# A change to a kernel

A Trainium2 kernel in raw Bass. Each change is traced through the code before it is run; then its result is given, and at the end why.

## The inputs

From the reference program:

~~~python
D_MODEL = 1024
BATCH = 1
SEQ = 512
DEPTH = 1
HEAD_DIM = 64
SB_HEADS = 8
SA_HEADS = 8
SA_KV_HEADS = 2
IDX_HEADS = 8
IDX_DIM = 32
TOPK_MAX = 256
Q_BLOCK = 128
D_FF = 4 * D_MODEL
EPS = 1e-6
SB_W = SB_HEADS * HEAD_DIM
SA_QW = SA_HEADS * HEAD_DIM
SA_KVW = SA_KV_HEADS * HEAD_DIM
IDX_QW = IDX_HEADS * IDX_DIM
SPLIT_SIZES = (SB_W, SB_W, SB_W, SA_QW, SA_KVW, SA_KVW, IDX_QW, IDX_DIM, IDX_HEADS, D_MODEL, D_MODEL)
PROJ_W = SB_W * 3 + SA_QW + 2 * SA_KVW + IDX_QW + IDX_DIM + IDX_HEADS + 2 * D_MODEL
kernel_name = "hybrid_stickbreak_dsa_gated_block"
_drawn_inputs = setup_inputs
def setup_inputs(seed: int = 0) -> dict:
    key = jax.random.key(seed)
    ks = jax.random.split(key, 16)
    L = DEPTH
    def nrm(k, shape, fan_in):
        return jax.random.normal(k, shape, jnp.float32) * (fan_in ** -0.5)
    def gain(k, shape):
        return 1.0 + 0.02 * jax.random.normal(k, shape, jnp.float32)
    return {
        "x": jax.random.normal(ks[0], (BATCH, SEQ, D_MODEL), jnp.float32),
        "norm_mix": gain(ks[1], (L, D_MODEL)),
        "w_in": nrm(ks[2], (L, D_MODEL, PROJ_W), D_MODEL),
        "q_norm_sb": gain(ks[3], (L, HEAD_DIM)),
        "k_norm_sb": gain(ks[4], (L, HEAD_DIM)),
        "q_norm_sa": gain(ks[5], (L, HEAD_DIM)),
        "k_norm_sa": gain(ks[6], (L, HEAD_DIM)),
        "w_branch_sb": nrm(ks[7], (L, SB_W, D_MODEL), SB_W),
        "w_branch_sa": nrm(ks[8], (L, SA_QW, D_MODEL), SA_QW),
        "w_out": nrm(ks[9], (L, D_MODEL, D_MODEL), D_MODEL),
        "norm_mlp": gain(ks[10], (L, D_MODEL)),
        "w_ff1": nrm(ks[11], (L, D_MODEL, D_FF), D_MODEL),
        "w_ff2": nrm(ks[12], (L, D_FF, D_MODEL), D_FF),
    }
def setup_inputs(seed=0):
    import zlib
    import numpy as np
    out = dict(_drawn_inputs(seed))
    spreads = {}
    factors = {'q_norm_sb': 8.0, 'k_norm_sb': 8.0, 'q_norm_sa': 8.0, 'k_norm_sa': 8.0, 'norm_mlp': 3.367}
    for name, (base, spread) in spreads.items():
        noise = np.random.default_rng([zlib.crc32(name.encode()), seed]).standard_normal(out[name].shape)
        drawn = base * np.exp(spread * noise) if base else spread * noise
        out[name] = __import__('jax').numpy.asarray(drawn.astype(out[name].dtype))
    for name, factor in factors.items():
        out[name] = (out[name] * factor).astype(out[name].dtype)
    return out
~~~

## The kernel

This version passes the check below. Parts that the changes do not touch are left out, as marked.

~~~python
from contextlib import ExitStack
import concourse.bass as bass
from concourse import mybir
ALU = mybir.AluOpType
ACT = mybir.ActivationFunctionType
AX = mybir.AxisListType
F32 = mybir.dt.float32
F32R = mybir.dt.float32r
I32 = mybir.dt.int32
BF16 = mybir.dt.bfloat16
P = 128
S = 512
D = 1024
FF = 4 * D
TB = S // P
KD = D // P
HD = 64
SBH = 8
SAH, SAKV = 8, 2
GQ = SAH // SAKV
IXH, IXD = 8, 32
TOPK = min(256, S // 4)
EPS = 1e-6
MASKED = -1e30
TAKEN = -3e38
C_QSB, C_KSB, C_VSB, C_QSA, C_KVI = 0, 512, 1024, 1536, 2048
C_KW = 2560
C_GATE = 2600
RAW, CUT, SLAB = 4, 2, 2048
GROUPS = [C_KVI, C_QSB, C_KSB, C_QSA, C_VSB]
KVI, QSB, KSB, QSA, VSB = range(5)
SL_PROJ = 0
SL_GATE = SL_PROJ + 2 * len(GROUPS)
SL_BR = SL_GATE + 8
SL_OUT = SL_BR + 4
SL_FF = SL_OUT + 4
FG = 4
SL_END = SL_FF + 8 * FG
ZCOL = [0, 512, 1024, 896]
ZW = 1280
WARM = (8, 27)
def block_kernel(nc, x, norm_mix, w_in, q_norm_sb, k_norm_sb, q_norm_sa, k_norm_sa,
                 w_branch_sb, w_branch_sa, w_out, norm_mlp, w_ff1, w_ff2, out):
    ctx = ExitStack()
    with ctx:
        def sb(name, shape, dt, where=ctx):
            return where.enter_context(nc.sbuf_tensor(name, shape, dt))
        def sem(name):
            return ctx.enter_context(nc.semaphore(name))
        raw = sb("raw", [P, RAW, SLAB], F32)
        cut_hi = sb("cut_hi", [P, CUT, SLAB], F32R)
        cut_lo = sb("cut_lo", [P, CUT, SLAB], F32R)
        a_hi = sb("a_hi", [P, KD, S], F32R)
        a_lo = sb("a_lo", [P, KD, S], F32R)
        gates = sb("gates", [P, 16, S], F32)
        qz_sb = sb("qz_sb", [P, SBH, S], F32)
        oT_sb = qz_sb[:, 0::2, :]
        qT_sa = sb("qT_sa", [P, 4, S], F32)
# ... lines 59 to 69 left out
        w_tok = sb("w_tok", [P, TB, IXH], F32)
# ... lines 71 to 86 left out
        lg = sb("lg", [P, 2, ZW], F32, early)
        sp_hi = sb("sp_hi", [P, ZW], F32R, early)
        sp_lo = sb("sp_lo", [P, ZW], F32R, early)
# ... lines 90 to 96 left out
        late.close()
        def slot(j, n=1):
            return gates[:, j:j + n, :].rearrange("p a b -> p (a b)")
        x_tok = gates[:, 0:8, :].rearrange("p (m a) b -> p m (a b)", m=TB)
        xres = x_tok
        SQ = 8
        def rows_t(u):
            return slot((10 if u < 8 else 12) + u % 2)
        xn2 = [slot(8, 2), slot(10, 2)]
        ff_sq, ff_relu = [slot(12), slot(13)], [slot(14), slot(15)]
        tok = [slot(0), slot(1)]
        qixT = [slot(3), slot(4)]
        kw_sb = slot(6)
        kz_ix = gates[:, 12:16, :]
        kw_raw = lg[:, 0, 0:320].rearrange("p (k c) -> p k c", k=KD)
        gain_rows = lg[0:20, 0, 384:512]
        kw_hi, kw_lo = (t[:, 0:320].rearrange("p (k c) -> p k c", k=KD) for t in (sp_hi, sp_lo))
        rel = [slot(7), slot(8)]
        MOFF = [0, 128, 384, 768]
        topmask = [topm[:, MOFF[b]:MOFF[b] + (b + 1) * P] for b in range(TB)]
        weights = [gates[:, a:a + 3, :].rearrange("p a b -> p (a b)")[:, 0:ZW] for a in (8, 11)]
        lg_flat = lg[:, :, :].rearrange("p a b -> p (a b)")
        sa_s = [lg_flat[:, j * S:(j + 1) * S] for j in range(4)]
        sa_bias = [qz_sb[:, 2 * j + 1, :] for j in range(4)]
        pT = [kv_sb[:, j].rearrange("p a b -> p (a b)").rearrange("p (g i r t) -> p g i r t", g=SAKV, i=4, r=2)
              for j in range(2)]
        ps = ctx.enter_context(nc.psum_tensor("ps", [P, 8 * S], F32))
        def bank(j, a=0, b=S):
            return ps[:, j * S + a:j * S + b]
# ... lines 126 to 135 left out
        nt_done, nt_gained, nt_hi, nt_cut = sem("nt_done"), sem("nt_gained"), sem("nt_hi"), sem("nt_cut")
        proj_done, sq_done, ss_done, hr_done = sem("proj_done"), sem("sq_done"), sem("ss_done"), sem("hr_done")
        proj_out, tr_done, tr_out = sem("proj_out"), sem("tr_done"), sem("tr_out")
        kix_done, kix_out, kix_rep, wT_done, w_ready = sem("kix_done"), sem("kix_out"), sem("kix_rep"), sem("wT_done"), sem("w_ready")
        rel_done, relu_done, score_done, causal_done, mask_ready, kix_zero, q_zero = sem("rel_done"), sem("relu_done"), sem("score_done"), sem("causal_done"), sem("mask_ready"), sem("kix_zero"), sem("q_zero")
        mask0 = sem("mask0")
        z_done, ln_done, sp_done, tri_done, a_done, av_done, osb_out = (sem(n) for n in (
            "z_done", "ln_done", "sp_done", "tri_done", "a_done", "av_done", "osb_out"))
# ... lines 144 to 153 left out
        def rows(w, r0, nk, c0, nc_):
            return w[r0:r0 + nk * P, c0:c0 + nc_].rearrange("(k p) c -> p k c", p=P)
# ... lines 156 to 178 left out
        def slab_arrived(i):
            n = sum(len(slab_source(j)) for j in range(i % RAW, i + 1, RAW))
            return raw_in[i % RAW], 16 * n
# ... lines 182 to 197 left out
        def cut_slot(i, part, k, nk):
            w = SLAB // nk
            slab = part[:, i % CUT, :]
            if i == SL_FF:
                slab = cut3_hi if part is cut_hi else cut3_lo
            return slab[:, k * w:(k + 1) * w]
        def act_cut(i, part=0, parts=1):
            if part == 0:
                nc.scalar.wait_ge(*slab_arrived(i))
                if i >= CUT and i != SL_FF:
                    nc.scalar.wait_ge(*slab_used(i - CUT))
            w = SLAB // parts
            cut = nc.scalar.activation(cut_slot(i, cut_hi, part, parts), raw[:, i % RAW, part * w:(part + 1) * w], ACT.Copy)
            if part == parts - 1:
                cut.then_inc(hi_done, 1)
        def dve_cut(i, part=0, parts=1):
            nc.vector.wait_ge(hi_done, i + 1)
            w = SLAB // parts
            cut = nc.vector.tensor_tensor(cut_slot(i, cut_lo, part, parts), raw[:, i % RAW, part * w:(part + 1) * w],
                                          cut_slot(i, cut_hi, part, parts).bitcast(F32), ALU.subtract)
            if part == parts - 1:
                cut.then_inc(lo_done, 1)
        def stationary_weights(i, k, nk, col, dst, rhs_hi, rhs_lo, start, stop):
            w_hi = cut_slot(i, cut_hi, k, nk)[:, col:col + P]
            w_lo = cut_slot(i, cut_lo, k, nk)[:, col:col + P]
            nc.tensor.matmul(dst, w_hi, rhs_hi, start=start, stop=False)
            nc.tensor.matmul(dst, w_hi, rhs_lo, start=False, stop=False)
            return nc.tensor.matmul(dst, w_lo, rhs_hi, start=False, stop=stop)
        def moving_weights(i, k, dst, l_hi, l_lo, start, stop):
            w_hi, w_lo = cut_slot(i, cut_hi, k, 4), cut_slot(i, cut_lo, k, 4)
            nc.tensor.matmul(dst, l_hi, w_hi, start=start, stop=False)
            nc.tensor.matmul(dst, l_hi, w_lo, start=False, stop=False)
            return nc.tensor.matmul(dst, l_lo, w_hi, start=False, stop=stop)
        def sa_head(n):
            r, g = divmod(n % 8, SAKV)
            return GQ * g + r
        block = ctx.enter_context(nc.Block())
        @block.sync
        def _(sp):
            def load(i):
                if i >= RAW:
                    sp.wait_ge(lo_done, i - RAW + 1)
                for p0, np_, nk, src in slab_source(i):
                    dst = raw[p0:p0 + np_, i % RAW, :].rearrange("p (k c) -> p k c", k=nk)
                    sp.dma_start(dst, src).then_inc(raw_in[i % RAW], 16)
            sp.dma_start(x_tok[:, 0, :], x_d[0:P, :]).then_inc(x_in[0], 16)
            sp.dma_start(gain_rows[0:8, :], norm_mix[0].rearrange("(a b) -> a b", b=P)).then_inc(gains_in, 16)
            sp.dma_start(gain_rows[8:16, :], norm_mlp[0].rearrange("(a b) -> a b", b=P)).then_inc(gains_in, 16)
            for j, g in enumerate((q_norm_sb, k_norm_sb, q_norm_sa, k_norm_sa)):
                sp.dma_start(gain_rows[16 + j:17 + j, :].rearrange("o (a b) -> o a b", b=HD),
                             g.unsqueeze(1).to_broadcast([1, 2, HD])).then_inc(gains_in, 16)
            load(0)
            sp.dma_start(x_tok[:, 1, :], x_d[P:2 * P, :]).then_inc(x_in[1], 16)
            load(1)
            for m in range(2, TB):
                sp.dma_start(x_tok[:, m, :], x_d[m * P:(m + 1) * P, :]).then_inc(x_in[m], 16)
            sp.dma_start(kw_raw, rows(win, 0, 8, C_KW, 40)).then_inc(kw_in, 16)
            for i in range(2, 6):
                load(i)
            sp.wait_ge(kix_zero, 1)
            sp.wait_ge(kix_out, 1)
            for q in range(4):
                sp.dma_start(kz_ix[32 * q:32 * q + 32, q, :], kw_sb[0:IXD, :]).then_inc(kix_rep, 16)
            for i in range(6, SL_OUT + 4):
                load(i)
            for m in range(TB):
                sp.wait_ge(mg_cut, 4 * (m // 2) + 4)
                sp.dma_start(xres[:, m, :], x_d[m * P:(m + 1) * P, :]).then_inc(x2_in[m], 16)
            for i in range(SL_OUT + 4, SL_END):
                load(i)
            for n in range(2):
                for m in range(TB):
                    sp.wait_ge(f2_out, 8 * (FG - 1) + 4 * n + m + 1)
                    sp.dma_start(out[0, m * P:(m + 1) * P, n * 512:(n + 1) * 512],
                                 xres[:, m, n * 512:(n + 1) * 512]).then_inc(y_out, 16)
            sp.wait_ge(y_out, 16 * 8)
        @block.gpsimd
        def _(pool):
            count = [0]
            def link(ins):
                count[0] += 1
                ins.then_inc(pool_self, 1)
                pool.wait_ge(pool_self, count[0])
# ... lines 281 to 291 left out
            def rows_rsqrt(m):
                pool.wait_ge(row_sq, m + 1)
                link(pool.tensor_scalar(row_ms[:, m:m + 1], row_ss[:, m:m + 1], 1.0 / D, EPS, ALU.mult, ALU.add))
                pool.tensor_tensor(row_r[:, m:m + 1], row_ms[:, m:m + 1], minus_half[:, 0:1],
                                   ALU.pow).then_inc(row_ready, 1)
# ... lines 297 to 299 left out
            for g in range(4):
                nh = 2 if g == KVI else 8
                for m in range(TB):
                    if g == KVI and m == 2:
                        pool.memset(kz_ix, 0.0).then_inc(kix_zero, 1)
                        pool.memset(kz_sa[:, :, :], 0.0).then_inc(q_zero, 1)
                    if g == QSB and m:
                        pool.wait_ge(score_done, 8 * m)
                        diag = topmask[m][:, m * P:(m + 1) * P]
                        pool.affine_select(out=diag, in_=diag, compare_op=ALU.is_ge, fill=MASKED, base=0,
                                           pattern=[[-1, P]], channel_multiplier=1).then_inc(causal_done, 1)
                    pool.wait_ge(ss_done, n_norm + 1)
                    j = n_norm % 2
# ... lines 313 to 316 left out
                if g == KVI:
                    pool.memset(qz_sb[:, :, :], 0.0).then_inc(q_zero, 1)
                if g == QSB:
                    link(pool.iota(dist_i, pattern=[[-1, S]], base=S - P, channel_multiplier=1))
# ... lines 321 to 325 left out
            for n in range(32):
# ... lines 327 to 330 left out
                if n % 8 == 0:
                    if b:
                        pool.wait_ge(mask_ready, b)
                    link(pool.tensor_scalar(bias, dist[:, (3 - b) * P:S], -0.5, None, ALU.mult))
                    pool.tensor_tensor(bias, bias, topmask[b], ALU.add).then_inc(bias_done, 1)
# ... lines 336 to 349 left out
        def _(act):
            A = nc.scalar.activation
            def norm_square(m, src, junk):
                A(junk, src, ACT.Square, accum_out=row_ss[:, m:m + 1]).then_inc(row_sq, 1)
            def norm_hi(u, dst):
                m, hf = divmod(u % 8, 2)
                act.wait_ge(nt_gained, u + 1)
                A(dst[:, 4 * hf:4 * hf + 4, m * P:(m + 1) * P],
                  rows_t(u).rearrange("p (a b) -> p a b", a=4), ACT.Copy).then_inc(nt_hi, 1)
# ... lines 359 to 377 left out
            for j in (16, 18):
                A(gain[:, j:j + 1], gain[:, j:j + 1], ACT.Copy, scale=HD ** -0.5).then_inc(gain_ready, 1)
            act.wait_ge(kw_in, 16)
            A(kw_hi, kw_raw, ACT.Copy).then_inc(kw_hi_done, 1)
            def square(n):
                g, m = divmod(n, TB)
                act.wait_ge(proj_done, n + 1)
                if n >= 1:
                    act.wait_ge(ss_done, n)
                w = P if g == KVI else S
                A(slot(2)[:, 0:w], bank(m, 0, w), ACT.Square).then_inc(sq_done, 1)
            def turned(n):
                g, m = divmod(n, TB)
                act.wait_ge(tr_done, n + 1)
                b, t = 4 + n % 2, slice(m * P, (m + 1) * P)
                if g == KVI:
                    for q in range(2):
                        p = slice(64 * q, 64 * q + 64)
                        A(kz_sa[p, q, t], bank(b, 0, P)[p, :], ACT.Copy, scale=gain[p, 19:20])
                    A(qixT[0][:, t], bank(b, P, 2 * P), ACT.Copy)
                    A(qixT[1][:, t], bank(b, 2 * P, 3 * P), ACT.Copy).then_inc(tr_out, 1)
                elif g == QSB:
                    for q in range(2):
                        p = slice(64 * q, 64 * q + 64)
                        ins = A(qz_sb[p, q::2, t], bank(b)[p, :].rearrange("p (a b) -> p a b", a=4), ACT.Copy,
                                scale=gain[p, 16:17])
                    ins.then_inc(tr_out, 1)
                else:
                    dst, gj = {KSB: (kT_sb, 17), QSA: (qT_sa, 18)}[g]
                    A(dst[:, :, t], bank(b).rearrange("p (a b) -> p a b", a=4), ACT.Copy,
                      scale=gain[:, gj:gj + 1]).then_inc(tr_out, 1)
            for g in range(5):
                if g == KVI:
                    for m in range(3):
                        square(m)
                else:
                    if g == QSB:
                        act.wait_ge(gain_ready, 3)
                        act.wait_ge(q_zero, 1)
                    if g == KSB:
                        act.wait_ge(q_zero, 2)
                    for m in range(TB):
                        turned(4 * (g - 1) + m)
                if g != QSB:
                    act_cut(2 * g + 2)
                if g == QSB:
                    act.wait_ge(wT_done, 1)
                    A(w_tok[:, :, :], bank(7, 0, TB * IXH).rearrange("p (a b) -> p a b", a=TB), ACT.Copy,
                      scale=IXH ** -0.5).then_inc(w_ready, 1)
                    for u in range(24):
                        w = (u // 8 + 2) * P
                        act.wait_ge(rel_done, u + 1)
                        if u >= 2:
                            act.wait_ge(score_done, u - 1)
                        A(rel[u % 2][:, 0:w], bank(6 + u % 2, 0, w), ACT.Relu, scale=IXD ** -0.5).then_inc(relu_done, 1)
                        if u == 1:
                            act_cut(2 * g + 2)
                        if u % 6 == 5 and u < 18:
                            square(4 * g + u // 6)
                if g < 4:
                    for m in range(3 if g in (KVI, QSB) else 0, TB):
                        square(4 * g + m)
                act_cut(2 * g + 3)
            def zset(h):
                return ps[:, 3 * (h % 2) * S:3 * (h % 2) * S + ZW]
            def log_part(h):
                act.wait_ge(z_done, h + 1)
                if h >= 2:
                    act.wait_ge(tri_done, h - 1)
                buf = lg[:, h % 2, :]
                A(buf, zset(h), ACT.Abs).then_inc(act_self, 1)
                act.wait_ge(act_self, 2 * h + 1)
                A(buf, buf, ACT.Exp, scale=-1.0).then_inc(act_self, 1)
                act.wait_ge(act_self, 2 * h + 2)
                A(buf, buf, ACT.Ln, bias=1.0).then_inc(ln_done, 1)
            def gate_out(f):
                act.wait_ge(gate_done, f + 1)
                A(gates[:, f, :], bank(7), ACT.Exp, scale=-1.0).then_inc(gate_exp, 1)
            glns = [0]
            def gate_sigmoid(f):
                act.wait_ge(gate_exp, f + 1)
                A(gates[:, f, :], gates[:, f, :], ACT.Ln, bias=1.0).then_inc(gate_ln, 1)
                glns[0] += 1
                act.wait_ge(gate_ln, glns[0])
                A(gates[:, f, :], gates[:, f, :], ACT.Exp, scale=-1.0).then_inc(gsb_ready if f < 8 else gsa_ready, 1)
            log_part(0)
            for h in range(SBH):
# ... lines 465 to 527 left out
            def ff1_hidden(c):
                act.wait_ge(f1_done, c + 1)
                A(ff_relu[c % 2], bank(6 + c % 2), ACT.Relu).then_inc(f1_relu, 1)
                act.wait_ge(f1_sq, c + 1)
                A(a_hi[:, c % KD, :], ff_sq[c % 2], ACT.Copy).then_inc(f1_hi, 1)
# ... lines 533 to 541 left out
        def _(dve):
            count = [0]
            def link(ins):
                count[0] += 1
                ins.then_inc(dve_self, 1)
                dve.wait_ge(dve_self, count[0])
            V = nc.vector
# ... lines 549 to 554 left out
            def norm_scale(m, dst, src):
                dve.wait_ge(row_ready, m + 1)
                V.tensor_scalar(dst, src, row_r[:, m:m + 1], None, ALU.mult).then_inc(row_scaled, 1)
            def norm_gain(u, g0):
                hf = u % 2
                dve.wait_ge(nt_done, u + 1)
                if u >= 2:
                    dve.wait_ge(nt_cut, u - 1)
                V.tensor_tensor(rows_t(u).rearrange("p (a b) -> p a b", a=4),
                                bank(4 + u % 2).rearrange("p (a b) -> p a b", a=4),
                                gain[:, g0 + 4 * hf:g0 + 4 * hf + 4].unsqueeze(2).to_broadcast([P, 4, P]),
                                ALU.mult).then_inc(nt_gained, 1)
            def norm_lo(u, hi, lo):
                m, hf = divmod(u % 8, 2)
                at = (slice(None), slice(4 * hf, 4 * hf + 4), slice(m * P, (m + 1) * P))
                dve.wait_ge(nt_hi, u + 1)
                V.tensor_tensor(lo[at], rows_t(u).rearrange("p (a b) -> p a b", a=4), hi[at].bitcast(F32),
                                ALU.subtract).then_inc(nt_cut, 1)
            def norm_block(m, g0, hi, lo):
                for u in (2 * m, 2 * m + 1):
                    norm_gain(u, g0)
                for u in (2 * m, 2 * m + 1):
                    norm_lo(u, hi, lo)
# ... lines 578 to 589 left out
            def topk_steps():
                for b in range(1, TB):
                    dve.wait_ge(causal_done, b)
                    for r in range(TOPK // 8):
                        link(V.max(best8[:, :], topmask[b]))
                        link(V.match_replace(out=topmask[b], in_to_replace=best8[:, :], in_values=topmask[b],
                                             imm_value=TAKEN))
                        yield
                    V.tensor_scalar(topmask[b], topmask[b], TAKEN * 0.5, MASKED, ALU.is_gt, ALU.mult).then_inc(mask_ready, 1)
                    yield
            steps = topk_steps()
            def topk(n):
                for _ in range(n):
                    next(steps, None)
            def head_sums(n):
                g, m = divmod(n, TB)
                nh = 2 if g == KVI else 8
                dve.wait_ge(sq_done, n + 1)
                if n >= 2:
                    dve.wait_ge(hr_done, n - 1)
                V.tensor_reduce(head_ss[:, n % 2, 0:nh], slot(2)[:, 0:nh * HD].rearrange("p (h d) -> p h d", d=HD),
                                AX.X, ALU.add).then_inc(ss_done, 1)
            def head_scaled(n):
                g, m = divmod(n, TB)
                nh = 2 if g == KVI else 8
                if n >= 2:
                    dve.wait_ge(tr_done, n - 1)
                dve.wait_ge(hr_done, n + 1)
                r = head_r[:, n % 2, 0:nh]
                if g == KVI:
                    V.tensor_copy(v_sa[:, m, :], bank(m, P, 2 * P))
                    V.tensor_copy(tok[n % 2][:, P:3 * P], bank(m, 2 * P, 4 * P))
                if g == QSA:
                    V.tensor_tensor(tok[n % 2].rearrange("p (r g d) -> p g r d", g=2, d=HD),
                                    bank(m).rearrange("p (g r d) -> p g r d", g=2, d=HD),
                                    r.rearrange("p (g r) -> p g r", g=2).unsqueeze(3).to_broadcast([P, 2, 4, HD]),
                                    ALU.mult).then_inc(proj_out, 1)
                else:
                    V.tensor_tensor(tok[n % 2][:, 0:nh * HD].rearrange("p (h d) -> p h d", d=HD),
                                    bank(m, 0, nh * HD).rearrange("p (h d) -> p h d", d=HD),
                                    r.unsqueeze(2).to_broadcast([P, nh, HD]), ALU.mult).then_inc(proj_out, 1)
            for g in range(5):
                if g == KVI:
                    head_sums(0)
                    head_scaled(0)
                    head_sums(1)
                    head_scaled(1)
                    head_sums(2)
                if g != QSB:
                    dve_cut(2 * g + 2)
                if g == QSB:
                    dve.wait_ge(w_ready, 1)
                    for u in range(24):
                        b, h = u // 8 + 1, u % 8
                        dve.wait_ge(relu_done, u + 1)
                        src, wgt = rel[u % 2][:, 0:(b + 1) * P], w_tok[:, b, h:h + 1]
                        if h == 0:
                            V.tensor_scalar(topmask[b], src, wgt, None, ALU.mult).then_inc(score_done, 1)
                        else:
                            dve.wait_ge(score_done, u)
                            V.scalar_tensor_tensor(out=topmask[b], in0=src, scalar=wgt, in1=topmask[b],
                                                   op0=ALU.mult, op1=ALU.add).then_inc(score_done, 1)
                        if u == 1:
                            dve_cut(2 * g + 2)
                        if u % 6 == 5 and u < 18:
                            head_sums(4 * g + u // 6)
                        if u in (9, 15):
                            head_scaled(4 * g + u // 6 - 1)
                if g < 4:
                    if g == KVI:
                        dve.wait_ge(kix_done, 1)
                        V.tensor_copy(kw_sb[0:40, :], bank(6)[0:40, :]).then_inc(kix_out, 1)
                    for m in range(2 if g in (KVI, QSB) else 0, TB):
                        if g > QSB or m == 3:
                            head_sums(4 * g + m)
                        if g >= KSB:
                            topk(1)
                        head_scaled(4 * g + m)
                else:
                    for m in range(TB):
                        dve.wait_ge(proj_done, 16 + m + 1)
                        V.tensor_copy(v_sb[:, m, :], bank(m)).then_inc(proj_out, 1)
                        topk(1)
# ... lines 673 to 675 left out
            def zset(h):
                return ps[:, 3 * (h % 2) * S:3 * (h % 2) * S + ZW]
            def softplus(h):
                buf = lg[:, h % 2, :]
                dve.wait_ge(ln_done, h + 1)
                link(V.scalar_tensor_tensor(out=buf, in0=zset(h), scalar=0.0, in1=buf, op0=ALU.max, op1=ALU.add))
                if h >= 1:
                    dve.wait_ge(tri_done, h)
                link(V.tensor_copy(sp_hi[:, :], buf))
                V.tensor_tensor(sp_lo[:, :], buf, sp_hi[:, :].bitcast(F32), ALU.subtract).then_inc(sp_done, 1)
            def sa_values_out(u):
                b, rp = divmod(u, 2)
                dve.wait_ge(pv_done, u + 1)
                V.tensor_copy(qT_sa[:, 2 * rp:2 * rp + 2, b * P:(b + 1) * P],
                              bank(4 + u % 2, 0, 2 * P).rearrange("p (a b) -> p a b", a=2)).then_inc(osa_out, 1)
            def sa_logits(n):
                w, j = (n // 8 + 1) * P, n % 4
                dve.wait_ge(s_done, n + 1)
                dve.wait_ge(bias_done, n + 1)
                dve.wait_ge(tri_done, 7 if n < 2 else 8)
                if n >= 4:
                    dve.wait_ge(pt_done, n - 3)
                V.tensor_tensor_reduce(out=sa_s[j][:, 0:w], in0=bank(n % 2, 0, w), in1=sa_bias[j][:, 0:w],
                                       scale=-1.0, scalar=3.0e38, op0=ALU.add, op1=ALU.min,
                                       accum_out=snmax[:, j:j + 1]).then_inc(smax_done, 1)
            def pair_out(c):
                dve.wait_ge(av_done, c + 1)
                V.tensor_copy(oT_sb[:, c, :], bank(6)).then_inc(osb_out, 1)
# ... lines 704 to 746 left out
            def add_to_x(n, m):
                part = xres[:, m, n * 512:(n + 1) * 512]
                return V.tensor_tensor(part, bank(m), part, ALU.add)
# ... lines 750 to 764 left out
            def ff1_square(c):
                dve.wait_ge(f1_relu, c + 1)
                if c >= 2:
                    dve.wait_ge(f1_cut, c - 1)
                V.scalar_tensor_tensor(out=ff_sq[c % 2], in0=bank(6 + c % 2), scalar=0.0, in1=ff_relu[c % 2],
                                       op0=ALU.max, op1=ALU.mult).then_inc(f1_sq, 1)
# ... lines 771 to 784 left out
        def _(pe):
            T = nc.tensor
            def norm_turn(m, src):
                pe.wait_ge(row_scaled, m + 1)
                for hf in range(2):
                    u = 2 * m + hf
                    if u >= 2:
                        pe.wait_ge(nt_gained, u - 1)
                    for k in range(4):
                        t = T.transpose(bank(4 + u % 2, k * P, (k + 1) * P),
                                        src[:, (4 * hf + k) * P:(4 * hf + k + 1) * P], ident[:, :])
                    t.then_inc(nt_done, 1)
            def keep_warm(n):
                for _ in range(n):
                    T.matmul(bank(6), ident_b, cold_b[:, :], start=True, stop=True)
# ... lines 800 to 803 left out
            T.transpose(bank(7, 0, 20), gain_rows[:, :], ident[0:20, 0:20]).then_inc(gain_t, 1)
            def slab_ready(i):
                pe.wait_ge(lo_done, i + 1)
            def project_part(g, half, m, between=None):
                for k in range(4):
                    kk, t = 4 * half + k, slice(m * P, (m + 1) * P)
                    mm = moving_weights(SL_PROJ + 2 * g + half, k, bank(m), a_hi[:, kk, t], a_lo[:, kk, t],
                                        start=(kk == 0), stop=(kk == 7))
                    if between is not None and k < 3:
                        between(2 * k)
                        between(2 * k + 1)
                return mm
            def project(g, half):
                slab_ready(SL_PROJ + 2 * g + half)
                for m in range(TB):
                    if half == 0:
                        pe.wait_ge(proj_out, 4 * (g - 1) + m + 1)
                    mm = project_part(g, half, m)
                    if half == 1:
                        mm.then_inc(proj_done, 1)
                    elif m == TB - 1:
                        mm.then_inc(half_done, 1)
                    if half == 0:
                        turn(4 * (g - 1) + m)
            def turn(n):
                g, m = divmod(n, TB)
                pe.wait_ge(proj_out, n + 1)
                if n >= 2:
                    pe.wait_ge(tr_out, n - 1)
                for k in range(3 if g == KVI else 4):
                    t = T.transpose(bank(4 + n % 2, k * P, (k + 1) * P), tok[n % 2][:, k * P:(k + 1) * P], ident[:, :])
                t.then_inc(tr_done, 1)
# ... lines 836 to 838 left out
            for m in range(TB):
# ... lines 840 to 845 left out
                if m == 1:
                    norm_turn(2, x_tok[:, 2, :])
                project_part(KVI, 1, m).then_inc(proj_done, 1)
                if m == 1:
                    norm_turn(3, x_tok[:, 3, :])
            pe.wait_ge(kw_cut, 1)
            for k in range(KD):
                T.matmul(bank(6)[0:40, :], kw_hi[:, k, :], a_hi[:, k, :], start=(k == 0), stop=False)
                T.matmul(bank(6)[0:40, :], kw_hi[:, k, :], a_lo[:, k, :], start=False, stop=False)
                mm = T.matmul(bank(6)[0:40, :], kw_lo[:, k, :], a_hi[:, k, :], start=False, stop=(k == KD - 1))
            mm.then_inc(kix_done, 1)
            def index_weights():
                pe.wait_ge(kix_out, 1)
                for m in range(TB):
                    t = T.transpose(bank(7, m * IXH, (m + 1) * IXH), kw_sb[32:40, m * P:(m + 1) * P], ident[32:40, 32:40])
                t.then_inc(wT_done, 1)
                pe.wait_ge(tr_out, 4)
                pe.wait_ge(kix_rep, 64)
                pe.wait_ge(w_ready, 1)
            def index_logits(u):
                b, h = u // 8 + 1, u % 8
                if u >= 2:
                    pe.wait_ge(relu_done, u - 1)
                T.matmul(bank(6 + u % 2, 0, (b + 1) * P), qixT[h // 4][:, b * P:(b + 1) * P],
                         kz_ix[:, h % 4, 0:(b + 1) * P], start=True, stop=True).then_inc(rel_done, 1)
            for g in range(1, 5):
                project(g, 0)
                if g == QSB:
                    index_weights()
                    slab_ready(3)
                    for m in range(TB):
                        project_part(g, 1, m, lambda o: index_logits(6 * m + o)).then_inc(proj_done, 1)
                else:
                    project(g, 1)
            def zt(h, i, t0=None):
                t0 = i if t0 is None else t0
                a = 3 * (h % 2) * S + ZCOL[i]
                return ps[:, a + (t0 - i) * P:a + (4 - i) * P]
            def logits(h):
                c = h // 2
                if h >= 2:
                    pe.wait_ge(a_done, h - 1)
                for i in range(4):
                    T.matmul(zt(h, i), kT_sb[:, c, i * P:(i + 1) * P], qz_sb[:, h, i * P:S],
                             start=(i != 3), stop=False, skip_group_check=True)
                    mm = T.matmul(zt(h, i)[:, 0:P], ident_b, mask_b, start=False, stop=False, skip_group_check=True)
                mm.then_inc(z_done, 1)
            def sum_later(h):
                pe.wait_ge(sp_done, h + 1)
                for i in range(4):
                    for j in range(i, 4):
# ... lines 897 to 901 left out
                        for part in (sp_hi, sp_lo):
                            mm = T.matmul(zt(h, i, j), tri_r if i == j else ones_r, part[:, a:a + (4 - j) * P],
                                          start=False, stop=False, skip_group_check=True)
                mm.then_inc(tri_done, 1)
            def weighted_values(c):
                pe.wait_ge(a_done, 2 * c + 2)
                if c >= 1:
                    pe.wait_ge(osb_out, c)
                for i in range(4):
                    for h in (2 * c, 2 * c + 1):
                        p0 = 64 * (h % 2)
                        mm = T.matmul(bank(6, i * P, S)[p0:p0 + 64, :], v_sb[:, i, h * HD:(h + 1) * HD],
                                      weights[h % 2][:, ZCOL[i]:ZCOL[i] + (4 - i) * P], start=(i == 0), stop=(i == 3),
                                      skip_group_check=True)
                mm.then_inc(av_done, 1)
            def gate(f, k0=0, k1=KD):
                i = SL_GATE + f // 2
                if k0 == 0:
                    slab_ready(i)
                    if f >= 1:
                        pe.wait_ge(gate_exp, f)
                for k in range(k0, k1):
                    mm = stationary_weights(i, k, KD, (f % 2) * P, bank(7), a_hi[:, k, :], a_lo[:, k, :],
                                            start=(k == 0), stop=(k == KD - 1))
                if k1 == KD:
                    mm.then_inc(gate_done, 1)
            def sa_scores(n):
                b = n // 8
                r, g = divmod(n % 8, SAKV)
                if n >= 2:
                    pe.wait_ge(smax_done, n - 1)
                T.matmul(bank(n % 2, 0, (b + 1) * P), qT_sa[:, r, b * P:(b + 1) * P],
                         kz_sa[:, g, 0:(b + 1) * P], start=True, stop=True).then_inc(s_done, 1)
# ... lines 935 to 953 left out
            def sa_turn(n):
                b = n // 8
                pe.wait_ge(pn_done, n + 1)
                if n >= 2:
                    pe.wait_ge(pt_out, n - 1)
                for i in range(b + 1):
                    t = T.transpose(bank(2 + n % 2, i * P, (i + 1) * P), sa_s[n % 4][:, i * P:(i + 1) * P], ident[:, :])
                t.then_inc(pt_done, 1)
            def sa_values(u):
                b = u // 2
                pe.wait_ge(pt_out, 4 * u + 4)
                if u >= 2:
                    pe.wait_ge(osa_out, u - 1)
                for i in range(b + 1):
                    for g in range(SAKV):
                        mm = T.matmul(bank(4 + u % 2, 0, 2 * P)[64 * g:64 * g + 64, :], v_sa[:, i, 64 * g:64 * g + 64],
                                      pT[u % 2][:, g, i], start=(i == 0), stop=(i == b))
                mm.then_inc(pv_done, 1)
# ... lines 972 to 1000 left out
            def out_part(n, half, m):
                for k in range(4):
                    kk, t = 4 * half + k, slice(m * P, (m + 1) * P)
                    if n == 0 and m == 0:
                        pe.wait_ge(mg_cut, kk + 1)
                    mm = moving_weights(SL_OUT + 2 * n + half, k, bank(m), a_hi[:, kk, t], a_lo[:, kk, t],
                                        start=(kk == 0), stop=(kk == 7))
                return mm
# ... lines 1009 to 1027 left out
            def ff1_part(c, t0, t1):
                for k in range(KD):
                    mm = stationary_weights(SL_FF + 8 * (c // 8) + c % 8 // 2, k, KD, (c % 2) * P,
                                            bank(6 + c % 2, t0, t1), b_hi[:, k, t0:t1], b_lo[:, k, t0:t1],
                                            start=(k == 0), stop=(k == KD - 1))
                return mm
# ... lines 1034 to 1069 left out
_INS = ["x", "norm_mix", "w_in", "q_norm_sb", "k_norm_sb", "q_norm_sa", "k_norm_sa",
        "w_branch_sb", "w_branch_sa", "w_out", "norm_mlp", "w_ff1", "w_ff2"]
_OUTS = [((1, S, D), "float32")]
def kernel(**inputs):
# ... lines 1074 to 1079 left out
    for name in _INS:
        a = _np.ascontiguousarray(inputs[name])
        arrays[f"in_{name}_dram"] = a
        args.append(nc.dram_tensor(f"in_{name}_dram", a.shape, _mybir.dt.from_np(a.dtype), kind="ExternalInput").ap())
    for i, (shape, dtype) in enumerate(_OUTS):
        dt = _mybir.dt.from_np(_np.dtype(dtype))
        args.append(nc.dram_tensor(f"out_{i}_dram", shape, dt, kind="ExternalOutput").ap())
# ... lines 1087 to 1091 left out
~~~

## The check

Each version is built for the chip and then run in the instruction-level simulator with its race detector on. The run must end, and the outputs must be finite and agree with the reference within bounds. A version can fail by a data race, a semaphore race, a deadlock, NaN or inf, wrong values, a read of memory that it has not written, or a refusal by the build. The simulator fills memory that was never written with NaN and refuses most reads of bytes that still belong to an earlier tile. The race detector takes semaphore waits and drains, with what follows from them, as order. Queue order serves between TensorE's matmuls and transposes, except in the row-tile case below; on another engine it does not order a compute instruction's write after an earlier compute instruction's read, whatever the distance. It also counts as data races, when nothing orders them, two engines on one PSUM bank and 32-partition quadrant, reads included; two matmuls from different row tiles of one tiling mode into one bank and quadrant; and two Pool instructions in which different Q7 cores both read or both write the same 16 partitions, the cores being counted from each operand's start partition. A wait on an engine's compute instruction covers its earlier compute instructions. Most reads of SBUF or PSUM bytes last written under another tensor's name are refused, padding included.

## Change 1, to the kernel above

~~~diff
--- before.py
+++ after.py
@@ -52,6 +52,12 @@
         cut_lo = sb("cut_lo", [P, CUT, SLAB], F32R)
         a_hi = sb("a_hi", [P, KD, S], F32R)
         a_lo = sb("a_lo", [P, KD, S], F32R)
+        stacks = ExitStack()
+        sb("below_k_stack", [P, 5, S], F32, stacks)
+        k_stack = sb("k_stack", [P, S], F32R, stacks)
+        sb("below_q_stack", [P, 2, S], F32, stacks)
+        q_stack = sb("q_stack", [P, IXH, S], F32R, stacks)
+        stacks.close()
         gates = sb("gates", [P, 16, S], F32)
         qz_sb = sb("qz_sb", [P, SBH, S], F32)
         oT_sb = qz_sb[:, 0::2, :]
@@ -105,17 +111,18 @@
         xn2 = [slot(8, 2), slot(10, 2)]
         ff_sq, ff_relu = [slot(12), slot(13)], [slot(14), slot(15)]
         tok = [slot(0), slot(1)]
-        qixT = [slot(3), slot(4)]
         kw_sb = slot(6)
-        kz_ix = gates[:, 12:16, :]
+        lg_flat = lg[:, :, :].rearrange("p a b -> p (a b)")
+        q_parts = [t[:, 0:2 * S].rearrange("p (a b) -> p a b", a=2) for t in (sp_hi, sp_lo)]
+        k_parts = [slot(3).bitcast(F32R), slot(4).bitcast(F32R)]
+        q_in, k_in = gates[:, 8:16, :], slot(5)
         kw_raw = lg[:, 0, 0:320].rearrange("p (k c) -> p k c", k=KD)
         gain_rows = lg[0:20, 0, 384:512]
         kw_hi, kw_lo = (t[:, 0:320].rearrange("p (k c) -> p k c", k=KD) for t in (sp_hi, sp_lo))
-        rel = [slot(7), slot(8)]
+        rel = [lg_flat[:, j * S:(j + 1) * S] for j in range(2)]
         MOFF = [0, 128, 384, 768]
         topmask = [topm[:, MOFF[b]:MOFF[b] + (b + 1) * P] for b in range(TB)]
         weights = [gates[:, a:a + 3, :].rearrange("p a b -> p (a b)")[:, 0:ZW] for a in (8, 11)]
-        lg_flat = lg[:, :, :].rearrange("p a b -> p (a b)")
         sa_s = [lg_flat[:, j * S:(j + 1) * S] for j in range(4)]
         sa_bias = [qz_sb[:, 2 * j + 1, :] for j in range(4)]
         pT = [kv_sb[:, j].rearrange("p a b -> p (a b)").rearrange("p (g i r t) -> p g i r t", g=SAKV, i=4, r=2)
@@ -136,8 +143,8 @@
         nt_done, nt_gained, nt_hi, nt_cut = sem("nt_done"), sem("nt_gained"), sem("nt_hi"), sem("nt_cut")
         proj_done, sq_done, ss_done, hr_done = sem("proj_done"), sem("sq_done"), sem("ss_done"), sem("hr_done")
         proj_out, tr_done, tr_out = sem("proj_out"), sem("tr_done"), sem("tr_out")
-        kix_done, kix_out, kix_rep, wT_done, w_ready = sem("kix_done"), sem("kix_out"), sem("kix_rep"), sem("wT_done"), sem("w_ready")
-        rel_done, relu_done, score_done, causal_done, mask_ready, kix_zero, q_zero = sem("rel_done"), sem("relu_done"), sem("score_done"), sem("causal_done"), sem("mask_ready"), sem("kix_zero"), sem("q_zero")
+        kix_done, kix_out, ix_stacked, wT_done, w_ready = sem("kix_done"), sem("kix_out"), sem("ix_stacked"), sem("wT_done"), sem("w_ready")
+        rel_done, relu_done, score_done, causal_done, mask_ready, q_zero, qix_hi, ix_ready = sem("rel_done"), sem("relu_done"), sem("score_done"), sem("causal_done"), sem("mask_ready"), sem("q_zero"), sem("qix_hi"), sem("ix_ready")
         mask0 = sem("mask0")
         z_done, ln_done, sp_done, tri_done, a_done, av_done, osb_out = (sem(n) for n in (
             "z_done", "ln_done", "sp_done", "tri_done", "a_done", "av_done", "osb_out"))
@@ -254,10 +261,16 @@
             sp.dma_start(kw_raw, rows(win, 0, 8, C_KW, 40)).then_inc(kw_in, 16)
             for i in range(2, 6):
                 load(i)
-            sp.wait_ge(kix_zero, 1)
             sp.wait_ge(kix_out, 1)
-            for q in range(4):
-                sp.dma_start(kz_ix[32 * q:32 * q + 32, q, :], kw_sb[0:IXD, :]).then_inc(kix_rep, 16)
+            for quad in range(4):
+                p = slice(IXD * quad, IXD * quad + IXD)
+                sp.dma_start(k_in[p, :], k_parts[quad % 2][0:IXD, :].bitcast(F32)).then_inc(ix_stacked, 16)
+            sp.wait_ge(tr_out, 4)
+            for quad in range(4):
+                p = slice(IXD * quad, IXD * quad + IXD)
+                for h in range(4):
+                    sp.dma_start(q_in[p, h::4, :],
+                                 q_parts[quad // 2][IXD * h:IXD * h + IXD, :, :].bitcast(F32)).then_inc(ix_stacked, 16)
             for i in range(6, SL_OUT + 4):
                 load(i)
             for m in range(TB):
@@ -301,11 +314,11 @@
                 nh = 2 if g == KVI else 8
                 for m in range(TB):
                     if g == KVI and m == 2:
-                        pool.memset(kz_ix, 0.0).then_inc(kix_zero, 1)
                         pool.memset(kz_sa[:, :, :], 0.0).then_inc(q_zero, 1)
-                    if g == QSB and m:
-                        pool.wait_ge(score_done, 8 * m)
-                        diag = topmask[m][:, m * P:(m + 1) * P]
+                    if g == KSB and m != 2:
+                        b = (1, 2, None, 3)[m]
+                        pool.wait_ge(score_done, 8 * b)
+                        diag = topmask[b][:, b * P:(b + 1) * P]
                         pool.affine_select(out=diag, in_=diag, compare_op=ALU.is_ge, fill=MASKED, base=0,
                                            pattern=[[-1, P]], channel_multiplier=1).then_inc(causal_done, 1)
                     pool.wait_ge(ss_done, n_norm + 1)
@@ -394,8 +407,8 @@
                     for q in range(2):
                         p = slice(64 * q, 64 * q + 64)
                         A(kz_sa[p, q, t], bank(b, 0, P)[p, :], ACT.Copy, scale=gain[p, 19:20])
-                    A(qixT[0][:, t], bank(b, P, 2 * P), ACT.Copy)
-                    A(qixT[1][:, t], bank(b, 2 * P, 3 * P), ACT.Copy).then_inc(tr_out, 1)
+                    A(q_parts[0][:, :, t], bank(b, P, 3 * P).rearrange("p (a b) -> p a b", a=2),
+                      ACT.Copy).then_inc(qix_hi, 1)
                 elif g == QSB:
                     for q in range(2):
                         p = slice(64 * q, 64 * q + 64)
@@ -406,6 +419,13 @@
                     dst, gj = {KSB: (kT_sb, 17), QSA: (qT_sa, 18)}[g]
                     A(dst[:, :, t], bank(b).rearrange("p (a b) -> p a b", a=4), ACT.Copy,
                       scale=gain[:, gj:gj + 1]).then_inc(tr_out, 1)
+            def index_relus(part):
+                for u in range(3 * part, 3 * part + 3):
+                    w = (u // 8 + 2) * P
+                    act.wait_ge(rel_done, u + 1)
+                    if u >= 2:
+                        act.wait_ge(score_done, u - 1)
+                    A(rel[u % 2][:, 0:w], bank(6 + u % 2, 0, w), ACT.Relu, scale=IXD ** -0.5).then_inc(relu_done, 1)
             for g in range(5):
                 if g == KVI:
                     for m in range(3):
@@ -416,26 +436,20 @@
                         act.wait_ge(q_zero, 1)
                     if g == KSB:
                         act.wait_ge(q_zero, 2)
+                        act.wait_ge(wT_done, 1)
+                        A(w_tok[:, :, :], bank(7, 0, TB * IXH).rearrange("p (a b) -> p a b", a=TB), ACT.Copy,
+                          scale=IXH ** -0.5).then_inc(w_ready, 1)
+                        act.wait_ge(ix_stacked, 20 * 16)
+                        A(q_stack[:, 0:4, :], q_in[:, 0:4, :], ACT.Copy).then_inc(ix_ready, 1)
                     for m in range(TB):
+                        if g == KSB:
+                            index_relus(m)
                         turned(4 * (g - 1) + m)
-                if g != QSB:
-                    act_cut(2 * g + 2)
-                if g == QSB:
-                    act.wait_ge(wT_done, 1)
-                    A(w_tok[:, :, :], bank(7, 0, TB * IXH).rearrange("p (a b) -> p a b", a=TB), ACT.Copy,
-                      scale=IXH ** -0.5).then_inc(w_ready, 1)
-                    for u in range(24):
-                        w = (u // 8 + 2) * P
-                        act.wait_ge(rel_done, u + 1)
-                        if u >= 2:
-                            act.wait_ge(score_done, u - 1)
-                        A(rel[u % 2][:, 0:w], bank(6 + u % 2, 0, w), ACT.Relu, scale=IXD ** -0.5).then_inc(relu_done, 1)
-                        if u == 1:
-                            act_cut(2 * g + 2)
-                        if u % 6 == 5 and u < 18:
-                            square(4 * g + u // 6)
+                act_cut(2 * g + 2)
                 if g < 4:
-                    for m in range(3 if g in (KVI, QSB) else 0, TB):
+                    for m in range(3 if g == KVI else 0, TB):
+                        if g == KSB:
+                            index_relus(TB + m)
                         square(4 * g + m)
                 act_cut(2 * g + 3)
             def zset(h):
@@ -628,6 +642,17 @@
                     V.tensor_tensor(tok[n % 2][:, 0:nh * HD].rearrange("p (h d) -> p h d", d=HD),
                                     bank(m, 0, nh * HD).rearrange("p (h d) -> p h d", d=HD),
                                     r.unsqueeze(2).to_broadcast([P, nh, HD]), ALU.mult).then_inc(proj_out, 1)
+            def index_scores(part):
+                for u in range(3 * part, 3 * part + 3):
+                    b, h = u // 8 + 1, u % 8
+                    dve.wait_ge(relu_done, u + 1)
+                    src, wgt = rel[u % 2][:, 0:(b + 1) * P], w_tok[:, b, h:h + 1]
+                    if h == 0:
+                        V.tensor_scalar(topmask[b], src, wgt, None, ALU.mult).then_inc(score_done, 1)
+                    else:
+                        dve.wait_ge(score_done, u)
+                        V.scalar_tensor_tensor(out=topmask[b], in0=src, scalar=wgt, in1=topmask[b],
+                                               op0=ALU.mult, op1=ALU.add).then_inc(score_done, 1)
             for g in range(5):
                 if g == KVI:
                     head_sums(0)
@@ -635,32 +660,36 @@
                     head_sums(1)
                     head_scaled(1)
                     head_sums(2)
-                if g != QSB:
-                    dve_cut(2 * g + 2)
                 if g == QSB:
+                    for m in range(TB):
+                        dve.wait_ge(qix_hi, m + 1)
+                        t = slice(m * P, (m + 1) * P)
+                        V.tensor_tensor(q_parts[1][:, :, t], bank(4 + m % 2, P, 3 * P).rearrange("p (a b) -> p a b", a=2),
+                                        q_parts[0][:, :, t].bitcast(F32), ALU.subtract).then_inc(tr_out, 1)
+                if g == KSB:
+                    dve.wait_ge(ix_stacked, 20 * 16)
+                    V.tensor_copy(k_stack[:, :], k_in)
+                    V.tensor_copy(q_stack[:, 4:8, :], q_in[:, 4:8, :]).then_inc(ix_ready, 1)
                     dve.wait_ge(w_ready, 1)
-                    for u in range(24):
-                        b, h = u // 8 + 1, u % 8
-                        dve.wait_ge(relu_done, u + 1)
-                        src, wgt = rel[u % 2][:, 0:(b + 1) * P], w_tok[:, b, h:h + 1]
-                        if h == 0:
-                            V.tensor_scalar(topmask[b], src, wgt, None, ALU.mult).then_inc(score_done, 1)
-                        else:
-                            dve.wait_ge(score_done, u)
-                            V.scalar_tensor_tensor(out=topmask[b], in0=src, scalar=wgt, in1=topmask[b],
-                                                   op0=ALU.mult, op1=ALU.add).then_inc(score_done, 1)
-                        if u == 1:
-                            dve_cut(2 * g + 2)
-                        if u % 6 == 5 and u < 18:
-                            head_sums(4 * g + u // 6)
-                        if u in (9, 15):
-                            head_scaled(4 * g + u // 6 - 1)
+                    for part in range(4):
+                        index_scores(part)
+                dve_cut(2 * g + 2)
                 if g < 4:
                     if g == KVI:
                         dve.wait_ge(kix_done, 1)
-                        V.tensor_copy(kw_sb[0:40, :], bank(6)[0:40, :]).then_inc(kix_out, 1)
-                    for m in range(2 if g in (KVI, QSB) else 0, TB):
-                        if g > QSB or m == 3:
+                        link(V.tensor_copy(k_parts[0][0:IXD, :], bank(6)[0:IXD, :]))
+                        V.tensor_tensor(k_parts[1][0:IXD, :], bank(6)[0:IXD, :], k_parts[0][0:IXD, :].bitcast(F32),
+                                        ALU.subtract)
+                        V.tensor_copy(kw_sb[32:40, :], bank(6)[32:40, :]).then_inc(kix_out, 1)
+                    if g == KSB:
+                        for part in range(4, 8):
+                            index_scores(part)
+                            if part < 7:
+                                head_sums(4 * g + part - 4)
+                            if part in (5, 6):
+                                head_scaled(4 * g + part - 5)
+                    for m in range(2 if g in (KVI, KSB) else 0, TB):
+                        if g in (QSB, QSA) or m == 3:
                             head_sums(4 * g + m)
                         if g >= KSB:
                             topk(1)
@@ -810,15 +839,14 @@
                     mm = moving_weights(SL_PROJ + 2 * g + half, k, bank(m), a_hi[:, kk, t], a_lo[:, kk, t],
                                         start=(kk == 0), stop=(kk == 7))
                     if between is not None and k < 3:
-                        between(2 * k)
-                        between(2 * k + 1)
+                        between(k)
                 return mm
-            def project(g, half):
+            def project(g, half, between=None):
                 slab_ready(SL_PROJ + 2 * g + half)
                 for m in range(TB):
                     if half == 0:
                         pe.wait_ge(proj_out, 4 * (g - 1) + m + 1)
-                    mm = project_part(g, half, m)
+                    mm = project_part(g, half, m, between and (lambda k: between(12 * half + 3 * m + k)))
                     if half == 1:
                         mm.then_inc(proj_done, 1)
                     elif m == TB - 1:
@@ -860,23 +888,19 @@
                     t = T.transpose(bank(7, m * IXH, (m + 1) * IXH), kw_sb[32:40, m * P:(m + 1) * P], ident[32:40, 32:40])
                 t.then_inc(wT_done, 1)
                 pe.wait_ge(tr_out, 4)
-                pe.wait_ge(kix_rep, 64)
+                pe.wait_ge(ix_ready, 2)
                 pe.wait_ge(w_ready, 1)
             def index_logits(u):
                 b, h = u // 8 + 1, u % 8
                 if u >= 2:
                     pe.wait_ge(relu_done, u - 1)
-                T.matmul(bank(6 + u % 2, 0, (b + 1) * P), qixT[h // 4][:, b * P:(b + 1) * P],
-                         kz_ix[:, h % 4, 0:(b + 1) * P], start=True, stop=True).then_inc(rel_done, 1)
+                T.matmul(bank(6 + u % 2, 0, (b + 1) * P), q_stack[:, h, b * P:(b + 1) * P],
+                         k_stack[:, 0:(b + 1) * P], start=True, stop=True).then_inc(rel_done, 1)
             for g in range(1, 5):
-                project(g, 0)
-                if g == QSB:
+                if g == KSB:
                     index_weights()
-                    slab_ready(3)
-                    for m in range(TB):
-                        project_part(g, 1, m, lambda o: index_logits(6 * m + o)).then_inc(proj_done, 1)
-                else:
-                    project(g, 1)
+                project(g, 0, index_logits if g == KSB else None)
+                project(g, 1, index_logits if g == KSB else None)
             def zt(h, i, t0=None):
                 t0 = i if t0 is None else t0
                 a = 3 * (h % 2) * S + ZCOL[i]
~~~

### Trace

1. The diff, hunk by hunk.
 - Allocation: `k_stack` and `q_stack` are allocated after `a_lo` and freed before `gates`.
 - Views: `q_parts` lies in `sp_hi`/`sp_lo`, `k_parts` in slots 3 and 4, `q_in` in slots 8-15, `k_in` in slot 5, and `rel` moves to `lg`.
 - Semaphores: `kix_rep` and `kix_zero` go. `ix_stacked`, `qix_hi` and `ix_ready` come.
 - Sync: 4 DMAs for k, then `wait_ge(tr_out, 4)`, then 16 DMAs for q.
 - Pool: the `kz_ix` memset goes, and the causal select moves to KSB.
 - ACT: `turned` writes `q_parts[0]`, and the index relus move from QSB to KSB.
 - DVE: low parts of q and k are formed, stacks are copied, and the index scores move to KSB.
 - PE: `index_weights()` moves before `project(KSB, 0)`, and `index_logits` run inside both KSB halves.

2. Allocation. A slot is 512*4 = 2048 bytes. The filler takes 5 slots, `k_stack` is slot 5, a filler takes slots 6-7, and `q_stack` takes slots 8-15. The sum is 16 slots, which is exactly `gates`, so peak space does not grow. `k_stack` covers `k_in` and `q_stack` covers `q_in`, byte for byte.
 Is a read made under a wrong name? `q_in` is written by DMA as `gates` and read as `gates`. `q_stack` is written by ACT (0:4) and DVE (4:8), and PE reads that name. Eight heads times four partition groups cover every byte. Both in-place copies read and write the same element at the same address. This closes on those lines.

3. Values. The quads give q hi, hi, lo, lo (`quad // 2`) against k hi, lo, hi, lo (`quad % 2`), so K=128 sums all four products. `q_in[p, h::4, :]` takes heads h and h+4, which match `a` = 0, 1 of `q_parts`. The arithmetic is right.

4. k parts. DVE waits `kix_done`, copies `bank(6)[0:IXD]` to `k_parts[0]` under `link`, subtracts with a single PSUM input, and copies `kw_sb[32:40]` with `kix_out`. The wait on `kix_out` covers the earlier DVE writes. Slots 3, 4 and 5 held `x_tok`, whose transposes `norm_turn(2)` and `norm_turn(3)` precede `kix_done` on PE. `index_weights` reads only rows 32:40, which are written.

5. q parts. `q_parts` shares `sp_hi`/`sp_lo` with `kw_hi`/`kw_lo`. Can ACT overwrite them too early? `turned(0)` waits `tr_done` 1, which follows the kix matmuls on PE. DVE waits `qix_hi`, so the ACT and DVE reads of bank 4 or 5 are ordered. `tr_out` 1-4 come from DVE, and ACT raises it from 5 on, after PE has passed `wait_ge(tr_out, 4)`. No unordered mix of the two engines' increments reaches a wait.

6. `rel` in `lg[:, 0, 0:1024]`. The earlier users, `kw_raw` and `gain_rows`, are read before the kix matmuls and by the gain transpose, and `rel_done` follows both on PE. The later user `log_part(0)` waits `z_done`, which follows PE waits on `proj_out` that DVE raises after the last score. Closed.

7. The moved waits. The PE order is now: `project(1, 0)` with `turn(0)` to `turn(3)`, `project(1, 1)`, then for g = 2 `index_weights()`, and only after it `project(2, 0)` with `turn(4)` to `turn(7)`. `index_weights()` ends with `pe.wait_ge(ix_ready, 2)` and `pe.wait_ge(w_ready, 1)`.
 The new name `ix_ready` has two increments: ACT's copy of `q_stack[:, 0:4]` at g == KSB, and DVE's copy of `q_stack[:, 4:8]` at g == KSB. PE therefore needs DVE to have entered its KSB iteration. Does DVE get there?

8. DVE in its KVI iteration: `head_scaled(2)` waits `tr_done` 1 and `head_scaled(3)` waits `tr_done` 2. `turn(0)` and `turn(1)` in `project(1, 0)` supply these without needing anything later from DVE. `proj_out` reaches 4.
 DVE in its QSB iteration: four subtracts on `qix_hi` 1-4, whose source is `tr_done` 1-4, so `tr_out` reaches 4. Then `dve_cut(4)` runs.
 The loop is `for m in range(2 if g in (KVI, KSB) else 0, TB)`, so m runs 0..3 at QSB, each trip with `head_sums(4 + m)` and `head_scaled(4 + m)`.
 - m = 0: n = 4, `dve.wait_ge(tr_done, n - 1)` asks 3, present.
 - m = 1: n = 5, asks 4, present after `turn(3)`.
 - m = 2: n = 6, asks 5.
 - m = 3: n = 7, asks 6.

9. Who raises `tr_done` to 5? Each `turn(n)` raises it once, and `turn(4)` is called by `project(2, 0)` at m = 0, since `4 * (g - 1) + m` = 4. That call stands after `index_weights()`. PE is held in `index_weights()` until `ix_ready` is 2. ACT can bring 1, but the second comes from DVE's KSB iteration, which stands behind `head_scaled(6)`.
 So DVE waits for `tr_done` 5, PE waits for `ix_ready` 2, and neither moves.

10. Could another path break the cycle? In the version before, `index_weights()` sat after `project(1, 0)` and needed only `w_ready`, `tr_out` and `kix_rep`, none of which depended on DVE's later head work. PE then ran on to `turn(4)`. In the new version the only printed call of `turn` is in `project`. The omitted PE lines near the KVI loop precede g = 1 and cannot transpose `tok` data of n = 4, whose `proj_out` 5 needs `proj_done` 5 from `project(1, 1)`. The wait itself is meaningful: `tok[0]` of n = 4 must be transposed before n = 6 overwrites it. ACT does not help: it finishes QSB, passes `wT_done` and `ix_stacked`, gives its one `ix_ready`, and then waits on `rel_done` 1, which PE cannot give.

11. Remaining places. Pool's select at KSB waits `score_done` 8, 16 and 24 at m = 0, 1 and 3, none of which is reached. SP's `wait_ge(tr_out, 4)` is met. The omitted `slab_used` and `slab_source` do not bear on the cycle.

12. Weighing. Names, bytes and arithmetic close. The `tr_done` 5 / `ix_ready` 2 cycle between DVE and PE is independent of timing and is met on every schedule. The run should stop with PE, DVE and the engines behind them waiting for ever.

Verdict before the run: it deadlocks (chance of passing: 3 in 100).

### Result

The version deadlocked.

~~~text
DeadlockException: Deadlock detected!
simulate(): machine quiescent with 12 timeline(s) still parked — deadlock:
  Core 0: DVE waits for PE, PE waits for DVE.
  Core 0: DVE is stuck at I-1550 (EventSemaphore, just before kernel.py:642): tr_done (Sem140) is 4 and must be >= 5. PE I-3017 (Matmult, kernel.py:862) would add 1, but comes 21 instructions after I-2994, where PE is stuck; 11 more instructions would add to it.
  Core 0: PE is stuck at I-2994 (EventSemaphore, just before kernel.py:235): ix_ready (Sem154) is 1 and must be >= 2. DVE I-1562 (TensorCopy, kernel.py:672) would add 1, but comes 8 instructions after I-1550, where DVE is stuck.
  Core 0: PL is stuck at I-287 (TensorScalarPtr, kernel.py:326): ss_done (Sem137) is 7 and must be >= 8. DVE I-1554 (TensorReduce, kernel.py:624) would add 1, but comes 3 instructions after I-1550, where DVE is stuck; 8 more instructions wou
~~~

## Trying a fix

Step 9 found it: DVE needs `tr_done` 5 (it is 4), PE needs `ix_ready` 2 (it is 1). PE must issue `turn(4)` and also `turn(5)` before `index_weights()`: moving only the stack copies would leave `head_scaled(7)` behind `index_logits(4)`, which needs DVE's first score.

~~~diff
--- before.py
+++ after.py
@@ -852,5 +852,5 @@
                     elif m == TB - 1:
                         mm.then_inc(half_done, 1)
-                    if half == 0:
+                    if half == 0 and (g != KSB or m >= 2):
                         turn(4 * (g - 1) + m)
             def turn(n):
@@ -899,4 +899,6 @@
             for g in range(1, 5):
                 if g == KSB:
+                    turn(4)
+                    turn(5)
                     index_weights()
                 project(g, 0, index_logits if g == KSB else None)
~~~

The two turns need only `proj_out` 5 and 6 and `tr_out` 3 and 4, so DVE passes `head_scaled(6)` and `head_scaled(7)` and reaches its copies. `wT_done` still puts ACT's fifth `tr_out` after the first four. `turn(6)` and `turn(7)` follow their logits, and the relus and scores alternate to 24. The risks are left-out `topk` counts, now two fewer calls at KSB, and races that the deadlock hid; these look smaller than the evidence for success. Chance of passing: 77 in 100.

The patched version passed the check.

The pass confirms that with `turn(4)` and `turn(5)` early no second cycle follows; the patched version was not run on a chip. It cures the fault and keeps the stacks, giving up those turns' place between KSB projection parts. The try's "must issue" them "before `index_weights()`" is too strong: the function's waits could instead move behind both turns, with the logits starting later. Neither hunk was tested alone.

## Why change 1 failed

The deciding rule is that a queue standing at a semaphore wait does not reach its later instructions. The Trainium skill on debugging hangs lists an unsatisfiable set of semaphore waits as a cause, so a chip would hang too. Before the change, `index_weights()` stood behind all four turns of `project(QSB, 0)`, and its waits needed nothing from DVE's later head work.

The trace in hindsight. The forecast of a deadlock was right, and by the real cause: steps 7 to 9 form the cycle.

Step 4 is false in "whose transposes `norm_turn(2)` and `norm_turn(3)`": slot 3 belongs to `x_tok[:, 1, :]`, turned by `norm_turn(1)`, and slots 4 and 5 to `x_tok[:, 2, :]`; `norm_turn(3)` reads slots 6 and 7. The call `norm_turn(1)` is not printed, so that closing rests in part on left-out lines.

Step 10 is false in "needed only `w_ready`, `tr_out` and `kix_rep`": `index_weights` also waited for `kix_out` 1, which DVE raises in its KVI iteration.

The result confirms the `ix_ready` count of step 10. The trace did not name the further dependence of `head_scaled(7)` on `turn(5)`, which stood behind index logits that need DVE's first score. No run showed it by itself, and the patched version, with both turns moved, passed.

To carry over. When a block of waits moves to another place in one engine's program, list what the producer of each awaited semaphore must itself wait for, directly or through other engines, and check that whatever part of it this engine gives comes before the new place; here `turn(4)` stood after the moved wait.
